# A change to a kernel

A Trainium2 kernel in raw Bass. Each change is traced through the code before it is run; then its result is given, and at the end why.

## The inputs

From the reference program:

~~~python
D_MODEL = 1024
BATCH = 1
SEQ = 512
DEPTH = 1
SB_HEADS = 16
SB_HEAD_DIM = 64
SB_WIDTH = SB_HEADS * SB_HEAD_DIM
RET_HEADS = 4
RET_QK_DIM = 256
RET_V_DIM = 2 * RET_QK_DIM
RET_QK_WIDTH = RET_HEADS * RET_QK_DIM
RET_V_WIDTH = RET_HEADS * RET_V_DIM
N_BRANCH = 2
BLOCK = 128
D_FF = -(-8 * D_MODEL // (3 * 256)) * 256
ROPE_BASE = 10000.0
EPS = 1e-6
N_MOD = 6
IN_SPLITS = (SB_WIDTH, 2 * SB_WIDTH, 3 * SB_WIDTH,
             3 * SB_WIDTH + RET_QK_WIDTH,
             3 * SB_WIDTH + 2 * RET_QK_WIDTH,
             3 * SB_WIDTH + 2 * RET_QK_WIDTH + RET_V_WIDTH,
             3 * SB_WIDTH + 2 * RET_QK_WIDTH + 2 * RET_V_WIDTH)
IN_WIDTH = 3 * SB_WIDTH + 2 * RET_QK_WIDTH + 2 * RET_V_WIDTH + N_BRANCH * D_MODEL
MEM_LEN = 256
MIX_WIDTH = D_MODEL
GDN_HEADS = 4
GDN_HEAD_DIM = 128
GDN_WIDTH = GDN_HEADS * GDN_HEAD_DIM
CFM_WIDTH = MIX_WIDTH - GDN_WIDTH
GDN_SHORT_CONV = 4
CHUNK = 64
CFM_KERNEL = 31
XATTN_HEADS = 4
D_FF_2 = 2816
FFN_CONV = 3
def setup_inputs(seed=0):
    out = dict(first_inputs(seed))
    for name, value in second_inputs(seed + 1).items():
        if name != "x":
            out[name + "_2"] = value
    return out
def setup_inputs(seed=0):
    import zlib
    import numpy as np
    out = dict(_drawn_inputs(seed))
    spreads = {}
    factors = {'g_norm1': 3.233,
     'b_branch': 8.0,
     'g_norm2': 3.221,
     'cfm_ln_b_2': 4.643,
     'ffn_conv_b_2': 3.966,
     'cfm_dw_b_2': 2.728}
    for name, (base, spread) in spreads.items():
        noise = np.random.default_rng([zlib.crc32(name.encode()), seed]).standard_normal(out[name].shape)
        drawn = base * np.exp(spread * noise) if base else spread * noise
        out[name] = jnp.asarray(drawn.astype(out[name].dtype))
    for name, factor in factors.items():
        out[name] = (out[name] * factor).astype(out[name].dtype)
    return out
~~~

## The kernel

This version passes the check below. Parts that the changes do not touch are left out, as marked.

~~~python
from contextlib import ExitStack, contextmanager
import numpy as np
import concourse.bass as bass
from concourse import mybir
F32 = mybir.dt.float32
F32R = mybir.dt.float32r
BF16 = mybir.dt.bfloat16
ALU = mybir.AluOpType
ACT = mybir.ActivationFunctionType
AX = mybir.AxisListType
P = 128
D = 1024
KT = D // P
T = 512
NB = T // P
EPS = 1e-6
UNIT = 1024
RING = 4
AHEAD = RING - 1
# ... lines 20 to 23 left out
RET_VT = 4
D_FF = 2816
FT = D_FF // P
N_MOD = 6
NEG = -1e30
MEM = 256
GDN_H = 4
CONV_G = 4
CONV_C = 31
CONV_F = 3
XH = 4
CFM_T = 4
# ... lines 36 to 43 left out
class At:
    def __init__(self, c, i=None, m=0):
        self.c, self.i, self.m = c, i, m
    def __add__(self, k):
        return At(self.c + k, self.i, self.m)
    def val(self):
        return self.c if self.i is None else self.i * self.m + self.c
    def slot(self, n):
        assert self.m % n == 0
        return self.c % n
    def div(self, n):
        assert self.m % n == 0
        return At(self.c // n, self.i, self.m // n)
class Count:
    def __init__(self, eng, sem):
        self.eng, self.sem, self.at = eng, sem, At(0)
    def own(self, ins):
        ins.then_inc(self.sem, 1)
        self.at = self.at + 1
        self.eng.wait_ge(self.sem, self.at.val())
    def next(self, n=1):
        self.at = self.at + n
        self.eng.wait_ge(self.sem, self.at.val())
    def skip(self, n=1):
        self.at = self.at + n
@contextmanager
def loop(eng, n, counts):
    start = [c.at.c for c, _ in counts]
    with eng.Fori(0, n) as i:
        for (c, per), s in zip(counts, start):
            c.at = At(s, i, per)
        yield i
        for (c, per), s in zip(counts, start):
            assert c.at.c == s + per, (str(c.sem), c.at.c - s, per)
    for (c, per), s in zip(counts, start):
        c.at = At(s + n * per)
# ... lines 80 to 84 left out
TILES = [
# ... lines 86 to 88 left out
AB, KVQ, GATE, CFM = 0, 1, 13, 17
LEVELS = 7
COLS = [
# ... lines 92 to 102 left out
U0, N_UNITS = starts(PHASES)
T0, _ = starts(TILES)
C0, N_COLS = starts(COLS)
# ... lines 106 to 126 left out
def build_program(nc, dram):
    ctx = ExitStack()
    with ctx:
# ... lines 130 to 138 left out
        def fixed(name, shape, dt=F32):
            return put(name, shape, dt)[0]
# ... lines 141 to 143 left out
        resid = fixed("resid", (P, KT, T))
        x_at = at[0]
        x_hi = fixed("x_hi", (P, KT, T), F32R)
        x_lo = fixed("x_lo", (P, KT, T), F32R)
        cols = fixed("cols", (P, N_COLS))
        small = fixed("small", (P, N_SMALL))
        mod = fixed("mod", (P, N_MOD * KT))
# ... lines 151 to 157 stand in the diff
        causal_b = fixed("causal_b", (P, P), BF16)
        halves = fixed("halves", (P, LEVELS, P), BF16)
        mask_b = fixed("mask_b", (P, P), BF16)
        rcol = fixed("rcol", (P, 32))
        spare = fixed("spare", (P, T))
        rs_sb = spare[:]
        norm_at = at[0]
        sqacc = fixed("sqacc", (P, T))
        sqt = fixed("sqt", (P, T))
        tn = fixed("tn", (P, 2, T))
        over = at[0]
        def overlay(start, *specs):
            out, o = [], start
            for name, shape, dt in specs:
                t, o = put(name, shape, dt, where=o)
                out.append(t)
            assert o <= nc.sbuf_usable_end, (specs, o - nc.sbuf_usable_end)
            return out, o
        gate_t = tn
        (ada0, adac0), _ = overlay(over, ("ada0", (P, 4, UNIT), F32), ("adac0", (P, 2, UNIT), F32))
# ... lines 178 to 194 left out
        (orh, orl, angles, adac, ada1), _ = overlay(
            o2, ("orh", (P, RET_VT, T), F32R), ("orl", (P, RET_VT, T), F32R),
            ("angles", (P, 2 * T), F32), ("adac", (P, UNIT), F32), ("ada1", (P, UNIT), F32))
        cos, sin = angles[:, 0:T], angles[:, T:2 * T]
        (m_hi,), _ = overlay(over, ("m_hi", (P, KT, T), F32R))
        (m_lo, mt), _ = overlay(o2, ("m_lo", (P, KT, T), F32R), ("mt", (P, 2, T), F32))
        (ht, h_hi, h_lo), _ = overlay(
            over, ("ht", (P, 2, T), F32), ("h_hi", (P, FT, T), F32R), ("h_lo", (P, FT, T), F32R))
        (qkvf, sgate, cfin, cfy, gb, gbt, egr, kb, kdec, vb), o3 = overlay(
            over, ("qkvf", (P, 12, T), F32), ("sgate", (P, GDN_H, T), F32), ("cfin", (P, CFM_T, T + CONV_C - 1), F32),
            ("cfy", (P, CFM_T, T), F32), ("gb", (P, T), F32), ("gbt", (P, NB, 64), F32), ("egr", (P, GDN_H, T), F32),
# ... lines 206 to 212 stand in the diff
        ngc, egc, bg, nega, egl = [gcols[:, n, :] for n in range(5)]
        abt = sgate[:, 0, :]
        (bt, xm, xt, dect), _ = overlay(x_at, *[(n, (P, NB, T), F32) for n in ("bt", "xm", "xt", "dect")])
        (memf, mem_hi, mem_lo, yv, kmt, vm, qx, px, pxt, xcols), _ = overlay(
            over, ("memf", (P, KT, MEM), F32), ("mem_hi", (P, KT, MEM), F32R), ("mem_lo", (P, KT, MEM), F32R),
            ("yv", (P, KT, T), F32), ("kmt", (P, KT, MEM), F32), ("vm", (P, 2, D), F32), ("qx", (P, KT, T), F32),
            ("px", (P, 2, NB, MEM), F32), ("pxt", (P, 2, 2 * T), F32), ("xcols", (P, 2, 3, NB), F32))
        (xo_hi, xo_lo, yv_o), _ = overlay(over, ("xo_hi", (P, KT, T), F32R), ("xo_lo", (P, KT, T), F32R),
                                          ("yv_o", (P, KT, T), F32))
        msq = qx[:, 0:4, :].rearrange("p k n -> p (k n)")
        ht2 = sqt
        (g_hi, g_lo), _ = overlay(over, ("g_hi", (P, FT, T), F32R), ("g_lo", (P, FT, T), F32R))
        (yv2,), _ = overlay(x_at, ("yv2", (P, KT, T), F32))
        acc = ctx.enter_context(nc.psum_tensor("acc", [P, 2 * T], F32))
        aux = ctx.enter_context(nc.psum_tensor("aux", [P, 6 * T], F32))
        rs = aux[:, 5 * T:6 * T]
        def bank(t):
            b = t.slot(2)
            return acc[:, b * T:(b + 1) * T]
# ... lines 232 to 234 left out
        hi_ready, lo_ready, unit_used = sem("hi_ready"), sem("lo_ready"), sem("unit_used")
        acc_free = [sem("acc_free0"), sem("acc_free1")]
        S = {n: sem(n) for n in (
            "dve_step", "act_step", "pool_step",
            "decay_free", "decay_loaded", "consts_loaded", "x_loaded", "tables_loaded", "consts_ready", "stored",
# ... lines 240 to 254 stand in the diff
            "cfn_ready", "osq_ready", "ostat_done", "on_ready", "gdn_over",
            "memsq_ready", "memstat_done", "memroot_ready", "memn_ready", "mem_hi_ready", "mem_ready",
            "km_ready", "vm_ready", "qx_ready", "xs_done", "xmax_ready", "px_ready", "pxn_ready", "px_turned",
            "pxt_ready", "xo_hi_ready", "xo_ready", "conv0_ready", "conv2_ready", "silu2_ready",
        )}
# ... lines 260 to 263 left out
        def _(sp_):
            def load(u):
                s = u.slot(RING)
                if u.i is not None or u.c >= RING:
                    sp_.wait_ge(lo_ready, (u + (1 - RING)).val())
                if u.i is None:
                    src = dram["weights"][u.c]
                else:
                    src = dram["weights"][bass.ds(u.val(), 1), :, :].rearrange("a p n -> (a p) n")
                sp_.dma_start(raw[s][:], src).then_inc(raw_loaded[s], 16)
            sp_.dma_start(cols[:], dram["cols"]).then_inc(S["consts_loaded"], 16)
            sp_.dma_start(small[:], dram["small"]).then_inc(S["consts_loaded"], 16)
            sp_.dma_start(halves[:], dram["halves"]).then_inc(S["consts_loaded"], 16)
            for n in range(16):
# ... lines 278 to 280 left out
                if n == 3:
                    sp_.dma_start(resid[:], dram["x"]).then_inc(S["x_loaded"], 16)
# ... lines 283 to 292 left out
            with sp_.Fori(0, RET_H) as i:
                for j in range(16):
                    if 6 <= j < 14:
                        n = At(2 * KT + j - 6, i, 8)
                        sp_.wait_ge(S["ada_used"], n.val())
# ... lines 298 to 307 left out
            sp_.wait_ge(S["x_ready"], X_MIX)
            sp_.dma_start(memf[:], dram["mem"]).then_inc(S["mem_loaded"], 16)
            load_units(U0["mix_out"] + 4, NU)
            for k in range(KT):
                sp_.wait_ge(S["resid_ready"], k + 1)
                sp_.dma_start(dram["out"][:, k, :], resid[:, k, :]).then_inc(S["stored"], 16)
            sp_.wait_ge(S["stored"], 16 * KT)
        @block.gpsimd
        def _(pool):
            step = Count(pool, S["pool_step"])
            rsq, used = Count(pool, S["rsq_ready"]), Count(pool, S["rsq_used"])
            def add_square(k):
# ... lines 320 to 322 left out
                if k == KT - 1:
                    pool.sem_inc(S["sq_ready"], 1)
# ... lines 325 to 328 left out
            def split_lo(u):
                s = u.slot(RING)
                pool.wait_ge(hi_ready, (u + 1).val())
                nc.gpsimd.tensor_tensor(w_lo[s][:], raw[s][:], w_hi[s][:].bitcast(F32),
                                        ALU.subtract).then_inc(lo_ready, 1)
            def split_units(first, end):
# ... lines 335 to 348 stand in the diff
                    pool.wait_ge(S["tap_ready"], m + 1)
                    tap_used.own(nc.gpsimd.tensor_tensor(cfy[:, n, :], cfy[:, n, :], tn[:, tap_used.at.c % 2, :],
                                                         ALU.add))
            pool.sem_inc(S["cf_pool"], 1)
            split_units(U0["mix_out"], U0["kv"])
# ... lines 354 to 364 left out
        def _(act):
            step = Count(act, S["act_step"])
            own = {n: Count(act, S[n]) for n in S}
            def f(out, in_, func=ACT.Copy, **kw):
                return nc.scalar.activation(out, in_, func, **kw)
            def split_hi(u):
                if u.i is None and u.c >= NU:
                    return
                s = u.slot(RING)
                act.wait_ge(raw_loaded[s], (u.div(RING).val() + 1) * 16)
                if u.i is not None or u.c >= RING:
                    act.wait_ge(unit_used, (u + (1 - RING)).val())
                f(w_hi[s][:], raw[s][:]).then_inc(hi_ready, 1)
            def root(scale):
                own["stat_ready"].next()
                own["root_ready"].own(f(rcol[:, 0:NB], rs[:, 0:NB], ACT.Sqrt, scale=scale, bias=eps[:, 0:1]))
            def norm_hi(shift):
                for k in range(KT):
                    own["normed"].next()
                    own["norm_hi"].own(f(x_hi[:, k, :], tn[:, k % 2, :], ACT.Identity,
                                         bias=mod[:, shift * KT + k:shift * KT + k + 1]))
# ... lines 386 to 395 left out
            def scaled_hi(gain):
                for k in range(KT):
                    scaled_tile(k, gain)
# ... lines 399 to 403 left out
            def normed_hi():
                for k in range(KT):
                    own["normed"].next()
                    own["norm_hi"].own(f(x_hi[:, k, :], tn[:, k % 2, :]))
# ... lines 408 to 418 left out
            for half in range(2):
                for j in range(4):
                    split_hi(At(4 * half + j + AHEAD))
                act.wait_ge(unit_used, 4 * half + 4)
# ... lines 423 to 427 left out
            def qk_tile(u, t, dst, scale):
                split_hi(u + AHEAD)
                act.wait_ge(unit_used, (u + 1).val())
# ... lines 431 to 447 left out
                    own["tile_done"].next()
# ... lines 449 to 469 left out
            def sb_gate(u, t, n, k):
                split_hi(u + AHEAD)
                act.wait_ge(unit_used, (u + 1).val())
                own["gate_ready"].own(f(gate_t[:, n, :], bank(t), ACT.Sigmoid,
                                        bias=cols[:, bass.ds(k + C0["b_branch"], 1)]))
                nc.scalar.sem_inc(acc_free[t.slot(2)], 1)
            sb_gate(At(U0["sb_out"]), At(23), 0, 0)
            own["tile_done"].next()
# ... lines 478 to 486 left out
            with loop(act, RET_H, [(own["rv_ready"], 4), (own["tile_done"], 8), (own["oraw_ready"], 4),
# ... lines 488 to 492 left out
                act.wait_ge(unit_used, (u0 + 8).val())
                for b in range(NB):
                    own["rv_ready"].own(f(rv[:, b, :], aux[:, (2 + b) * T:(3 + b) * T]))
                def gate(e):
                    split_hi(u0 + 8 + e + AHEAD)
                    act.wait_ge(unit_used, (u0 + 8 + e + 1).val())
                    own["gate_ready"].own(f(gate_t[:, e % 2, :], bank(At(e)), ACT.Silu))
                    nc.scalar.sem_inc(acc_free[e % 2], 1)
# ... lines 501 to 505 left out
                for e in range(RET_VT):
                    own["tile_done"].next()
                    own["oraw_ready"].own(f(oraw[:, e, :], bank(At(e))))
                    nc.scalar.sem_inc(acc_free[e % 2], 1)
# ... lines 510 to 516 left out
                own["tile_done"].skip(4)
                for j in range(4):
                    split_hi(u0 + 12 + j + AHEAD)
            with loop(act, 2, [(own["gate_ready"], 4), (own["merged_f"], 4), (own["merged_hi"], 4)]) as i:
                for n in range(4):
                    u = At(U0["merge"] + n, i, 4)
                    split_hi(u + AHEAD)
                    act.wait_ge(unit_used, (u + 1).val())
                    own["gate_ready"].own(f(gate_t[:, n % 2, :], bank(At(n)), ACT.Sigmoid,
                                            bias=cols[:, bass.ds(i * 4 + (C0["b_branch"] + KT + n), 1)]))
                    nc.scalar.sem_inc(acc_free[n % 2], 1)
# ... lines 528 to 535 left out
            with loop(act, FT // 2, [(own["gate_ready"], 2), (own["hidden_f"], 2), (own["hidden_hi"], 2)]) as i:
                for n in range(2):
                    u, t = At(U0["ff_in"] + 2 * n, i, 4), At(2 * n)
                    split_hi(u + AHEAD)
                    act.wait_ge(unit_used, (u + 1).val())
                    own["gate_ready"].own(f(gate_t[:, n, :], bank(t), ACT.Silu))
                    nc.scalar.sem_inc(acc_free[t.slot(2)], 1)
                    split_hi(u + 1 + AHEAD)
                    own["hidden_f"].next()
                    own["hidden_hi"].own(f(h_hi[:, bass.ds(i * 2 + n, 1), :].rearrange("p a n -> p (a n)"),
# ... lines 546 to 590 stand in the diff
                cfm_gate(n)
            own["gc_done"].next()
            own["egc_ready"].own(f(egc[:], aux[:, 4 * T + 32:4 * T + 48], ACT.Exp))
            cfm_gate(3)
            for j in range(25, 28):
# ... lines 596 to 601 left out
            def decays(c):
                b = 3 * (c % 2)
                own["gc_masked"].next()
                for h in range(GDN_H):
                    ins = f(dect[:, c, h * P:(h + 1) * P], aux[:, b * T + h * P:b * T + (h + 1) * P], ACT.Exp,
                            bias=ngc[:, c * 4 + h:c * 4 + h + 1])
# ... lines 608 to 613 left out
            def cfm_taps(m):
                for _ in range(min(m, len(taps))):
                    n, j = taps.pop(0)
                    x, w = cfin[:, n, j:j + T], cols[:, C0["cfm_conv"] + n * CONV_C + j:C0["cfm_conv"] + n * CONV_C + j + 1]
                    if j == 0:
                        own["tap_ready"].own(f(cfy[:, n, :], x, ACT.Identity, scale=w,
                                               bias=cols[:, C0["cfm_b"] + n:C0["cfm_b"] + n + 1]))
                        continue
                    if made[0] >= 2:
                        act.wait_ge(S["tap_used"], made[0] - 1)
# ... lines 624 to 628 left out
            act.wait_ge(S["cfin_ready"], CFM_T)
# ... lines 630 to 686 left out
            for n in range(KT):
                u, t = At(U0["kv"] + n), At(T0["kv"] + n)
                split_hi(u + AHEAD)
                act.wait_ge(unit_used, (u + 1).val())
# ... lines 691 to 694 left out
            for half in range(2):
# ... lines 696 to 701 left out
                act.wait_ge(unit_used, U0["kv"] + 12 + 4 * half)
# ... lines 703 to 707 left out
            XSC = (KT // XH * P) ** -0.5
            def exps(h):
                own["xmax_ready"].next()
                for t in range(NB):
                    ins = f(px[:, h % 2, t, :], aux[:, (h % 2) * 2 * T + t * MEM:(h % 2) * 2 * T + (t + 1) * MEM], ACT.Exp,
                            scale=XSC, bias=xcols[:, h % 2, 0, t:t + 1], accum_out=xcols[:, h % 2, 1, t:t + 1])
                    (step if t < NB - 1 else own["px_ready"]).own(ins)
            own["tile_done"].skip(6)
# ... lines 716 to 723 left out
                    own["tile_done"].next()
# ... lines 725 to 731 left out
            with loop(act, FT // 2, [(own["conv0_ready"], 4), (own["conv2_ready"], 4), (own["silu2_ready"], 2),
                                     (own["hidden_f"], 2), (own["hidden_hi"], 2)]) as i:
                def first_tap(n, m):
                    u, t = At(U0["up"] + 2 * n + m, i, 4), At(T0["up"] + 2 * n + m, i, 4)
                    split_hi(u + AHEAD)
                    act.wait_ge(unit_used, (u + 1).val())
# ... lines 738 to 752 left out
        def _(dve):
# ... lines 754 to 758 left out
            def free(t):
                V.sem_inc(acc_free[t.slot(2)], 1)
            def at_tile(buf, k):
                return buf[:, bass.ds(k, 1), :].rearrange("p a n -> p (a n)")
            def take_rs():
                own["rs_ready"].next()
                step.own(V.tensor_copy(rs_sb, rs))
            def evict(dst, t, end=None):
                (end or step).own(V.tensor_tensor(dst, bank(t), rs_sb, ALU.mult))
                free(t)
# ... lines 769 to 775 stand in the diff
            ready.own(V.tensor_scalar(mask_b[:], sm["keep"], -NEG, NEG, ALU.mult, ALU.add))
            ready.own(V.tensor_scalar(causal_b[:], sm["tri"], -NEG, NEG, ALU.mult, ALU.add))
            def ada(w, dst, k):
                c = c_act[:, k:k + 1]
                if k == 0:
                    return V.tensor_scalar(dst[:], w, c, None, ALU.mult)
                return V.scalar_tensor_tensor(dst[:], w, c, dst[:], ALU.mult, ALU.add)
            def invert():
                own["root_ready"].next()
                own["recip_ready"].own(V.reciprocal(rcol[:, 0:NB], rcol[:, 0:NB]))
# ... lines 786 to 798 left out
            def norm(gain, shift):
                own["rs_ready"].next()
                def low(k):
                    own["norm_hi"].next()
                    own["x_ready"].own(V.scalar_tensor_tensor(x_lo[:, k, :], tn[:, k % 2, :], shift[:, k:k + 1],
                                                              x_hi[:, k, :].bitcast(F32), ALU.add, ALU.subtract))
                for k in range(KT):
                    own["normed"].own(V.scalar_tensor_tensor(tn[:, k % 2, :], resid[:, k, :], gain[:, k:k + 1], rs,
                                                             ALU.mult, ALU.mult))
# ... lines 808 to 823 left out
            def pair(t, first, p, last=False):
# ... lines 825 to 832 left out
                def low(h):
                    own["sp_hi_ready"].next()
                    own["sp_split"].own(V.tensor_tensor(sp_lo[h][:], sp[h][:], sp_hi[h][:].bitcast(F32), ALU.subtract))
# ... lines 836 to 896 left out
            own["tile_done"].skip(PAIRS)
            own["sq_ready"].skip(1)
            with loop(dve, RET_H, [(own["recip_ready"], 1), (own["rs_ready"], 1), (step, 10 + 3 + 6 + 1 + 1 + 16), (own["qk_rot"], 2), (own["ada_used"], 8), (own["ada1_loaded"], 16 * KT),
# ... lines 900 to 909 left out
                for j in range(NB):
                    a, w = TRI_AT[j], TRI_W[j]
                    ins = V.tensor_tensor(rsc[:, a:a + w], aux[:, a:a + w], decay[:, 0:w], ALU.mult)
                    (step if j < NB - 1 else own["rsc_ready"]).own(ins)
                V.sem_inc(S["decay_free"], 1)
# ... lines 915 to 929 left out
                own["tile_done"].skip(RET_VT)
                take_rs()
                for n in range(KT):
                    if n % 2 == 0:
                        own["tile_done"].next()
                    else:
                        dve.wait_ge(unit_used, (u0 + 12 + n // 2 + 1).val())
# ... lines 937 to 950 left out
            def residual(t, k, gate, last=None):
                r = at_tile(resid, k)
                step.own(V.scalar_tensor_tensor(r, bank(t), mod[:, bass.ds(k + gate * KT, 1)], r, ALU.mult, ALU.add))
                free(t)
                step.own(V.tensor_tensor(sqt[:], r, r, ALU.mult))
                step.own(V.tensor_tensor(sqacc[:], sqacc[:], sqt[:], ALU.add))
            step.own(V.memset(sqacc[:], 0.0))
            with loop(dve, 2, [(step, 12)]) as i:
                for n in range(4):
                    dve.wait_ge(unit_used, At(U0["out"] + n + 1, i, 4).val())
                    residual(At(n), i * 4 + n, 2)
            V.sem_inc(S["sq_ready"], 1)
# ... lines 963 to 965 left out
            with loop(dve, FT // 2, [(own["gate_ready"], 2), (own["hidden_f"], 2), (own["hidden_hi"], 2),
                                     (own["hidden"], 2)]) as i:
                for n in range(2):
                    u, t = At(U0["ff_in"] + 2 * n + 1, i, 4), At(2 * n + 1)
                    own["gate_ready"].next()
                    dve.wait_ge(unit_used, (u + 1).val())
                    own["hidden_f"].own(V.tensor_tensor(ht[:, n, :], bank(t), gate_t[:, n, :], ALU.mult))
                    free(t)
# ... lines 974 to 990 stand in the diff
                return x.rearrange("p (h n) -> p h n", h=GDN_H)
            def spread(x):
                return x.rearrange("p (h a) -> p h a", a=1).broadcast_to([P, GDN_H, P])
            def repeat(x):
# ... lines 995 to 1003 stand in the diff
                def low(k):
                    own["norm_hi"].next()
                    own["x_ready"].own(V.scalar_tensor_tensor(x_lo[:, k, :], resid[:, k, :], x_gain[:, k:k + 1],
                                                              x_hi[:, k, :].bitcast(F32), ALU.mult, ALU.subtract))
                for k in range(KT):
                    if y is None:
                        own["res_ready"].own(V.scalar_tensor_tensor(resid[:, k, :], resid[:, k, :], gain[:, k:k + 1], rs,
                                                                    ALU.mult, ALU.mult))
                    else:
                        step.own(V.scalar_tensor_tensor(y[:, k, :], y[:, k, :], gain[:, k:k + 1], rs, ALU.mult, ALU.mult))
                        own["res_ready"].own(V.tensor_tensor(resid[:, k, :], resid[:, k, :], y[:, k, :], ALU.add))
                    if k:
                        low(k - 1)
                low(KT - 1)
                own["sq_ready"].skip()
                invert()
                take_rs()
            def normed_residual(y, gain, x_gain):
# ... lines 1022 to 1024 left out
                    own["res_ready"].own(V.tensor_tensor(resid[:, k, :], resid[:, k, :], y[:, k, :], ALU.add))
# ... lines 1026 to 1028 left out
                def low(k):
                    own["norm_hi"].next()
                    own["x_ready"].own(V.tensor_tensor(x_lo[:, k, :], tn[:, k % 2, :], x_hi[:, k, :].bitcast(F32),
                                                       ALU.subtract))
                for k in range(KT):
                    own["normed"].own(V.scalar_tensor_tensor(tn[:, k % 2, :], resid[:, k, :], x_gain[:, k:k + 1], rs,
                                                             ALU.mult, ALU.mult))
# ... lines 1036 to 1079 stand in the diff
            own["hs_ready"].next()
            own["k_normed"].own(V.tensor_tensor(flat(kf), flat(kf), aux[:, 0:4 * T], ALU.mult))
            own["gb_turned"].next()
            own["gbt_ready"].own(V.tensor_copy(gbt[:], aux[:, 4 * T:5 * T].rearrange("p (c n) -> p c n", c=NB)[:, :, 0:64]))
            cfm_in(1)
            own["hs_ready"].next()
            own["q_normed"].own(V.scalar_tensor_tensor(flat(qf), flat(qf), P ** -0.5, aux[:, 0:4 * T], ALU.mult, ALU.mult))
# ... lines 1087 to 1093 left out
            def cfm_taps(m):
                for _ in range(min(m, len(taps))):
                    n, j = taps.pop(0)
                    if (n, j) == (CFM_T - 1, CFM_SHARED):
                        dve.wait_ge(S["tap_used"], CFM_SHARED - 1)
# ... lines 1099 to 1106 left out
                own["kb_ready"].own(V.tensor_tensor(kb[:].rearrange("p (h n) -> p h n", h=GDN_H)[:, :, c * P:(c + 1) * P],
                                                    kf[:, :, c * P:(c + 1) * P], heads(aux[:, b * T:(b + 1) * T]), ALU.mult))
# ... lines 1109 to 1160 left out
            for c in range(NB):
                if c + 1 < NB:
                    after, add = state[c % 2], aux[:, 4 * T:5 * T]
# ... lines 1164 to 1184 left out
            def low(k, src):
                own["norm_hi"].next()
                own["x_ready"].own(V.tensor_tensor(x_lo[:, k, :], src, x_hi[:, k, :].bitcast(F32), ALU.subtract))
# ... lines 1188 to 1211 left out
                V.sem_inc(S["sq_ready"], 1)
# ... lines 1213 to 1216 left out
                sublayer_tile(At(T0["mix_out"] + n), yv[:, n, :])
# ... lines 1218 to 1254 left out
            own["tile_done"].skip(KT)
# ... lines 1256 to 1285 left out
                    own["hidden_f"].own(V.tensor_tensor(ht2[:], tn[:, 0, :], tn[:, 1, :], ALU.mult))
                    own["hidden_hi"].next()
                    own["hidden"].own(V.tensor_tensor(at_tile(g_lo, i * 2 + n), ht2[:], at_tile(g_hi, i * 2 + n).bitcast(F32),
                                                      ALU.subtract))
            step.own(V.memset(sqacc[:], 0.0))
            with loop(dve, 2, [(step, 12), (own["tile_done"], 3)]) as i:
                for n in range(4):
                    if n < 3:
                        own["tile_done"].next()
# ... lines 1295 to 1302 left out
                own["resid_ready"].own(V.tensor_tensor(resid[:, k, :], resid[:, k, :], yv2[:, k, :], ALU.add))
        @block.tensor
        def _(pe):
# ... lines 1306 to 1331 left out
            def lead(phase, t0, hi, lo, ready, between=None):
                u, t = At(U0[phase]), At(t0)
                pair_tiles(u, t, hi, lo, ready)
                if between:
                    between()
                tile(u + 2, t + 2, hi, lo)
                tile(u + 3, t + 3, hi, lo)
# ... lines 1339 to 1364 left out
            def spread(at_, col, blocks=NB):
                for b in range(blocks):
                    m = M(aux[:, at_ + b * P:at_ + (b + 1) * P], rcol[:, col + b:col + b + 1].broadcast_to([P, P]), ident,
                          start=True, stop=True)
                return m
# ... lines 1370 to 1376 left out
            def stat_spread():
                stat()
                spread_rs()
# ... lines 1380 to 1391 left out
            token_tiles(At(0), (0, 1, 2, 3), ready=own["x_ready"])
# ... lines 1393 to 1407 left out
                m.then_inc(S["tile_done"], 1)
# ... lines 1409 to 1461 left out
            with loop(pe, RET_H, [(own["qk_rot"], 2), (own["rv_ready"], 4), (own["rsc_ready"], 1), (own["sq_ready"], 1), (own["recip_ready"], 1),
                                  (own["ada_used"], 8), (own["or_ready"], 4)]) as i:
                u0, t0 = At(U0["ret"], i, 16), At(t_ret, i, 20)
# ... lines 1465 to 1478 left out
                for e in range(RET_VT):
# ... lines 1480 to 1485 left out
                    m.then_inc(S["tile_done"], 1)
# ... lines 1487 to 1492 left out
                def project(n, e):
                    wh, wl = weights(u0 + 12 + n // 2)
                    at_, t = (n % 2) * RET_VT + e, t0 + 12 + n
                    m = three(bank(t), wt(wh, at_), wt(wl, at_), orh[:, e, :], orl[:, e, :], e == 0, e == RET_VT - 1)
                    if e == RET_VT - 1:
                        m.then_inc(unit_used if n % 2 else S["tile_done"], 1)
                wait_bank(t0 + 12)
                wait_bank(t0 + 13)
# ... lines 1501 to 1504 left out
                for n in range(2, KT):
                    wait_bank(t0 + 12 + n)
# ... lines 1507 to 1518 left out
            def down(phase, t0, hi, lo):
# ... lines 1520 to 1522 left out
                with pe.Fori(0, 2) as i:
                    for n in range(4):
                        t = At(t0 + n, i, 4)
                        wait_bank(t)
                        for k in range(FT):
                            if n == 0 and k >= FT - 2:
                                pe.wait_ge(S["hidden"], (done + (k + 3 - FT)).val())
                            at_ = n * FT + k
# ... lines 1531 to 1535 left out
                            if at_ == 4 * FT - 1:
                                weights(u + 1)
                                m.then_inc(unit_used, 2)
                            elif at_ % KT == KT - 1:
                                m.then_inc(unit_used, 1)
# ... lines 1541 to 1550 stand in the diff
                    tile(At(U0["gdn_in"] + KVQ + 4 + n, i, 4), At(T0["gdn_in"] + KVQ + 4 + n, i, 4), x_hi, x_lo)
            for n in range(GDN_H):
                tile(g0 + GATE + n, t0 + GATE + n, x_hi, x_lo)
            def head_sums(at_, src):
                for h in range(GDN_H):
                    m = column_sums(at_ + h * NB, [src[:, h * T:(h + 1) * T]])
                return m
            def head_spread(col):
                for h in range(GDN_H):
                    m = spread(h * T, col + h * NB)
                m.then_inc(S["hs_ready"], 1)
# ... lines 1562 to 1569 left out
            head_sums(4 * T + 16, vb).then_inc(S["gstat_done"], 1)
# ... lines 1571 to 1581 left out
            M(aux[:, 4 * T + 32:4 * T + 48], tri, gbt[:, :, 0:GDN_H], start=True, stop=True).then_inc(S["gc_done"], 1)
            cfm_pair(2)
            cfm_pair(3)
            def rows(c):
# ... lines 1586 to 1589 left out
                m.then_inc(S["gc_row"], 1)
# ... lines 1591 to 1593 left out
                m.then_inc(S["beta_row"], 1)
# ... lines 1595 to 1598 left out
            def lower(c):
                b = 3 * (c % 2)
                own["egr_ready"].next()
                for h in range(GDN_H):
                    m = M(aux[:, b * T + h * P:b * T + (h + 1) * P], ident_b[:], causal_b[:], start=False, stop=True,
                          skip_group_check=True)
                m.then_inc(S["gc_masked"], 1)
                own["kb_ready"].next()
                for h in range(GDN_H):
                    at_ = slice(h * T + c * P, h * T + (c + 1) * P)
# ... lines 1609 to 1714 left out
            pair_tiles(u, t, x_hi, x_lo, own["x_ready"])
# ... lines 1716 to 1763 left out
                    m.then_inc(S["tile_done"], 1)
# ... lines 1765 to 1868 left out
def kernel(**inputs):
# ... lines 1870 to 1873 left out
    dram = {n: nc.dram_tensor(f"in_{n}", a.shape, mybir.dt.from_np(a.dtype), kind="ExternalInput").ap()
            for n, a in arrays.items()}
    dram["out"] = nc.dram_tensor("out", (P, KT, T), F32, kind="ExternalOutput").ap()
# ... lines 1877 to 1880 left out
~~~

## The check

Each version is built for the chip and then run in the instruction-level simulator with its race detector on. The run must end, and the outputs must be finite and agree with the reference within bounds. A version can fail by a data race, a semaphore race, a deadlock, NaN or inf, wrong values, a read of memory that it has not written, or a refusal by the build. The simulator fills memory that was never written with NaN and refuses most reads of bytes that still belong to an earlier tile. The race detector takes semaphore waits and drains, with what follows from them, as order. Queue order serves between TensorE's matmuls and transposes, except in the row-tile case below; on another engine it does not order a compute instruction's write after an earlier compute instruction's read, whatever the distance. It also counts as data races, when nothing orders them, two engines on one PSUM bank and 32-partition quadrant, reads included; two matmuls from different row tiles of one tiling mode into one bank and quadrant; and two Pool instructions in which different Q7 cores both read or both write the same 16 partitions, the cores being counted from each operand's start partition. A wait on an engine's compute instruction covers its earlier compute instructions. Most reads of SBUF or PSUM bytes last written under another tensor's name are refused, padding included.

## Change 1, to the kernel above

~~~diff
--- before.py
+++ after.py
@@ -151,7 +151,8 @@
         gain1 = fixed("gain1", (P, KT))
         gain2 = fixed("gain2", (P, KT))
         c_act = fixed("c_act", (P, KT))
-        eps = fixed("eps", (P, 1))
+        eps = fixed("eps", (P, 2))
+        two_sums = fixed("two_sums", (P, KT + 1))
         negtri_r = fixed("negtri_r", (P, P), F32R)
         negone_r = fixed("negone_r", (P, P), F32R)
         ident_b = fixed("ident_b", (P, P), BF16)
@@ -206,7 +207,7 @@
             ("kb", (P, GDN_H * T), F32), ("kdec", (P, GDN_H * T), F32), ("vb", (P, GDN_H * T), F32))
         (solve, gcols), _ = overlay(o3, ("solve", (P, 4, T), F32), ("gcols", (P, 5, 16), F32))
         kf, vf, qf = qkvf[:, 0:4, :], qkvf[:, 4:8, :], qkvf[:, 8:12, :]
-        (cin, abx), _ = overlay(o3, ("cin", (P, 2, T + CONV_G - 1), F32), ("abx", (P, T), F32))
+        (abx,), _ = overlay(o3, ("abx", (P, T), F32))
         att = [sqt, spare]
         state = [sqacc[:], gb[:]]
         bm = [solve[:, 2, :], solve[:, 3, :], gb[:]]
@@ -240,15 +241,15 @@
             "ada0_loaded0", "ada0_loaded1", "ada0_loaded2", "ada0_loaded3", "ada1_loaded", "ada_used",
             "ada_ready", "c_ready_act",
             "sq_ready", "stat_ready", "root_ready", "recip_ready", "rs_ready", "res_ready", "rsq_ready", "rsq_used",
-            "hs_ready", "hrecip_ready", "glogit_ready", "tap_ready", "tap_used", "normed", "norm_hi", "x_ready",
+            "hs_ready", "hrecip_ready", "tap_ready", "tap_used", "normed", "norm_hi", "x_ready",
             "v_ready", "z_ready", "log_ready", "sp_ready", "sp_hi_ready", "sp_split",
             "log_a_ready", "prob_ready", "qk_hi_ready", "qk_ready", "vp_ready", "tile_done", "osb_hi_ready", "osb_ready",
             "gate_ready", "msb_ready", "qk_rot", "rv_ready", "rsc_done", "rsc_ready", "oraw_ready",
             "oprod_ready", "orh_ready", "or_ready", "merged_f", "merged_hi", "merged",
-            "resid_ready", "hidden_f", "hidden_hi", "hidden",
+            "resid_ready", "gb_clear", "hidden_f", "hidden_hi", "hidden",
             "mem_loaded", "nega_ready", "ab_ready", "gb_ready", "gb_turned", "gbt_ready", "gc_done", "egc_ready", "gc_seen",
-            "conv_ready", "kvq_ready", "gsq_ready", "gstat_done", "groot_ready", "k_normed", "q_normed",
-            "sgate_ready", "cfin_ready", "gc_row", "egr_ready", "gc_masked", "dec_ready", "beta_row", "kb_ready",
+            "tap_made", "conv_ready", "kvq_ready", "gsq_ready", "gstat_done", "groot_ready", "k_normed", "q_normed",
+            "cfin_ready", "gc_row", "egr_ready", "gc_masked", "dec_ready", "beta_row", "kb_ready",
             "kk_done", "xt_ready", "x_turned", "x_first", "kv_turned", "kv_token", "bm_ready", "zz_done", "zs_ready",
             "xz_done", "x_upd", "qk_done", "at_ready", "wt_done", "nwt_ready", "vnew_done", "vnew_ready", "o_done",
             "o_ready", "s_done", "s_ready", "qe_ready", "cf_pool", "cf_dve", "cfsum_done", "cfc_ready", "cfsq_ready",
@@ -335,14 +336,13 @@
                 with pool.Fori(0, (end - first) // RING) as i:
                     for j in range(RING):
                         split_lo(At(first + j, i, RING))
-            split_units(0, U0["gdn_in"])
+            split_units(0, U0["mix_out"])
             def next_phase(first, end):
                 for j in range(AHEAD):
                     split_lo(At(first + j))
                 add_squares()
                 split_lo(At(first + AHEAD))
                 split_units(first + RING, end)
-            next_phase(U0["gdn_in"], U0["mix_out"])
             tap_used = Count(pool, S["tap_used"])
             for m, (n, j) in enumerate(POOL_TAPS):
                 if j:
@@ -546,45 +546,54 @@
                                            ht[:, n, :]))
             for u in range(U0["ff_out"], U0["ff_out"] + 24):
                 split_hi(At(u + AHEAD))
-            root(1.0 / D)
-            own["nega_ready"].own(f(nega[0:GDN_H, 0:1], cols[0:GDN_H, C0["a_log"]:C0["a_log"] + 1], ACT.Exp))
+                if u == U0["ff_out"] + 8:
+                    own["nega_ready"].own(f(nega[0:GDN_H, 0:1], cols[0:GDN_H, C0["a_log"]:C0["a_log"] + 1], ACT.Exp))
+            nc.scalar.preload_act_table_set("sqrt_and_others")
+            own["res_ready"].next()
+            f(sqt[:], resid[:, KT - 1, :], ACT.Square).then_inc(S["sq_ready"], 1)
+            own["stat_ready"].next()
+            step.own(f(rcol[:, 0:NB], rs[:, 1:2 * NB:2], ACT.Sqrt, scale=1.0 / D, bias=eps[:, 1:2]))
+            own["root_ready"].own(f(rcol[:, NB:2 * NB], rs[:, 0:2 * NB:2], ACT.Sqrt, scale=1.0 / D, bias=eps[:, 0:1]))
             norm_g = [cols[:, C0["norm_g"] + n * KT:C0["norm_g"] + (n + 1) * KT] for n in range(6)]
-            scaled_hi(norm_g[0])
-            root(1.0 / D)
+            normed_hi()
             g0, t0 = At(U0["gdn_in"]), At(T0["gdn_in"])
             def free(t):
                 nc.scalar.sem_inc(acc_free[t.slot(2)], 1)
             for j in range(2):
                 split_hi(g0 + j + AHEAD)
-            own["glogit_ready"].next()
-            dt = cols[0:GDN_H, C0["dt_bias"]:C0["dt_bias"] + 1]
-            step.own(f(gb[32:32 + GDN_H, :], tn[32:32 + GDN_H, 1, :], ACT.Sigmoid))
-            step.own(f(abx[0:GDN_H, :], tn[0:GDN_H, 1, :], ACT.Identity, bias=dt))
-            step.own(f(abt[0:GDN_H, :], tn[0:GDN_H, 1, :], ACT.Abs, bias=dt))
+            act.wait_ge(unit_used, U0["gdn_in"] + 1)
+            dt, logits = cols[0:GDN_H, C0["dt_bias"]:C0["dt_bias"] + 1], bank(t0)
+            own["gb_clear"].next()
+            step.own(f(gb[32:32 + GDN_H, :], logits[32:32 + GDN_H, :], ACT.Sigmoid))
+            step.own(f(abx[0:GDN_H, :], logits[0:GDN_H, :], ACT.Identity, bias=dt))
+            step.own(f(abt[0:GDN_H, :], logits[0:GDN_H, :], ACT.Abs, bias=dt))
+            free(t0)
             step.own(f(abt[0:GDN_H, :], abt[0:GDN_H, :], ACT.Exp, scale=-1.0))
             own["ab_ready"].own(f(abt[0:GDN_H, :], abt[0:GDN_H, :], ACT.Ln, bias=1.0))
-            nc.scalar.sem_inc(S["kvq_ready"], 2)
-            own["kvq_ready"].skip(2)
-            with loop(act, 3, [(own["conv_ready"], 4), (own["kvq_ready"], 4)]) as i:
-                for n in range(4):
-                    split_hi(At(U0["gdn_in"] + 1 + KVQ + n + AHEAD, i, 4))
-                    own["conv_ready"].next()
-                    own["kvq_ready"].own(f(qkvf[:, bass.ds(i * 4 + n, 1), :].rearrange("p a n -> p (a n)"),
-                                           tn[:, n % 2, :], ACT.Silu))
+            def last_tap(u, t, y, k):
+                act.wait_ge(unit_used, (u + 1).val())
+                own["tap_made"].own(f(y, bank(t), scale=cols[:, C0["gdn_conv"] + (k + 1) * CONV_G - 1:C0["gdn_conv"] + (k + 1) * CONV_G]))
+            for k in range(3 * GDN_H):
+                split_hi(g0 + KVQ + k + 1 + AHEAD)
+                last_tap(g0 + KVQ + k, t0 + KVQ + k, qkvf[:, k, :], k)
+                own["conv_ready"].next()
+                own["kvq_ready"].own(f(qkvf[:, k, :], qkvf[:, k, :], ACT.Silu))
             def flat(x):
                 return x.rearrange("p k n -> p (k n)")
             own["gsq_ready"].own(f(kdec[:], flat(kf), ACT.Square))
             own["gsq_ready"].own(f(vb[:], flat(qf), ACT.Square))
             for n in range(GDN_H):
                 split_hi(g0 + GATE + n + 1 + AHEAD)
-                own["glogit_ready"].next()
-                own["sgate_ready"].own(f(sgate[:, n, :], tn[:, n % 2, :], ACT.Silu))
+                act.wait_ge(unit_used, U0["gdn_in"] + GATE + n + 1)
+                step.own(f(sgate[:, n, :], bank(t0 + GATE + n), ACT.Silu))
+                free(t0 + GATE + n)
             own["gstat_done"].next()
             own["groot_ready"].own(f(rcol[:], aux[:, 4 * T:4 * T + 32], ACT.Sqrt, bias=eps[:, 0:1]))
             def cfm_gate(n):
                 split_hi(g0 + CFM + 2 * n + 1 + AHEAD)
-                own["glogit_ready"].next()
-                own["gate_ready"].own(f(gate_t[:, n % 2, :], gate_t[:, n % 2, :], ACT.Sigmoid))
+                act.wait_ge(unit_used, U0["gdn_in"] + CFM + 2 * n + 1)
+                own["gate_ready"].own(f(gate_t[:, n % 2, :], bank(t0 + CFM + 2 * n), ACT.Sigmoid))
+                free(t0 + CFM + 2 * n)
                 if n < 3:
                     split_hi(g0 + CFM + 2 * n + 2 + AHEAD)
             for n in range(3):
@@ -769,7 +778,8 @@
             dve.wait_ge(S["consts_loaded"], 48)
             sm = {n: small[:, SM0[n]:SM0[n] + P] for n, _ in SMALL}
             ready = own["consts_ready"]
-            ready.own(V.memset(eps[:], EPS))
+            step.own(V.memset(eps[:, 0:1], EPS))
+            ready.own(V.memset(eps[:, 1:2], EPS * EPS))
             ready.own(V.tensor_copy(negtri_r[:], sm["neg_tri"]))
             ready.own(V.tensor_scalar(negone_r[:], sm["ones"], -1.0, None, ALU.mult))
             ready.own(V.tensor_copy(ident_b[:], sm["ident"]))
@@ -974,17 +984,34 @@
                     own["hidden_hi"].next()
                     own["hidden"].own(V.tensor_tensor(at_tile(h_lo, i * 2 + n), ht[:, n, :],
                                                       at_tile(h_hi, i * 2 + n).bitcast(F32), ALU.subtract))
-            step.own(V.memset(sqacc[:], 0.0))
-            with loop(dve, 2, [(step, 12), (own["tile_done"], 3)]) as i:
-                for n in range(4):
-                    if n < 3:
-                        own["tile_done"].next()
+            g_f = cols[:, C0["g_final"]:C0["g_final"] + KT]
+            step.own(V.tensor_tensor(two_sums[:, 0:KT], g_f, g_f, ALU.mult))
+            step.own(V.tensor_scalar(two_sums[:, 0:KT], two_sums[:, 0:KT], EPS, None, ALU.add))
+            step.own(V.memset(two_sums[:, KT:KT + 1], 1.0))
+            step.own(V.tensor_tensor(gain1[:], g_f, cols[:, C0["norm_g"]:C0["norm_g"] + KT], ALU.mult))
+            for n in range(KT):
+                r = resid[:, n, :]
+                if n % 4 < 3:
+                    own["tile_done"].next()
+                else:
+                    dve.wait_ge(unit_used, U0["ff_out"] + 12 * (n // 4 + 1))
+                last = n == KT - 1
+                (own["res_ready"] if last else step).own(V.scalar_tensor_tensor(r, bank(At(n)), mod[:, 5 * KT + n:5 * KT + n + 1],
+                                                                             r, ALU.mult, ALU.add))
+                free(At(n))
+                if n == 0:
+                    step.own(V.tensor_tensor(sqacc[:], r, r, ALU.mult))
+                    step.own(V.tensor_scalar(spare[:], sqacc[:], two_sums[:, 0:1], None, ALU.mult))
+                elif not last:
+                    step.own(V.tensor_tensor(sqt[:], r, r, ALU.mult))
+                    step.own(V.scalar_tensor_tensor(spare[:], sqt[:], two_sums[:, n:n + 1], spare[:], ALU.mult, ALU.add))
+                    if n < KT - 2:
+                        step.own(V.tensor_tensor(sqacc[:], sqacc[:], sqt[:], ALU.add))
                     else:
-                        dve.wait_ge(unit_used, At(U0["ff_out"] + 12, i, 12).val())
-                    residual(At(n), i * 4 + n, 5)
-            V.sem_inc(S["sq_ready"], 1)
-            own["sq_ready"].skip()
-            invert()
+                        V.tensor_tensor(sqacc[:], sqacc[:], sqt[:], ALU.add).then_inc(S["sq_ready"], 1)
+                        own["sq_ready"].skip(2)
+            own["root_ready"].next()
+            own["recip_ready"].own(V.reciprocal(rcol[:, 0:2 * NB], rcol[:, 0:2 * NB]))
             def param(name, k=0, n=1):
                 return cols[:, C0[name] + k:C0[name] + k + n]
             def heads(x):
@@ -995,9 +1022,6 @@
                 return x.rearrange("p (a n) -> p a n", a=1).broadcast_to([P, GDN_H, P])
             def flat(x):
                 return x.rearrange("p k n -> p (k n)")
-            step.own(V.memset(gb[:], 0.0))
-            step.own(V.memset(cin[:, :, 0:CONV_G - 1], 0.0))
-            step.own(V.memset(cfin[:, :, 0:CONV_C - 1], 0.0))
             norm_g = [param("norm_g", n * KT, KT) for n in range(6)]
             def next_residual(y, gain, x_gain):
                 own["rs_ready"].next()
@@ -1036,44 +1060,46 @@
                     if k:
                         low(k - 1)
                 low(KT - 1)
-            next_residual(None, param("g_final", 0, KT), norm_g[0])
+            def low(k):
+                own["norm_hi"].next()
+                own["x_ready"].own(V.tensor_tensor(x_lo[:, k, :], tn[:, k % 2, :], x_hi[:, k, :].bitcast(F32), ALU.subtract))
+            own["rs_ready"].next()
+            for k in range(KT):
+                own["normed"].own(V.scalar_tensor_tensor(tn[:, k % 2, :], resid[:, k, :], gain1[:, k:k + 1], rs,
+                                                         ALU.mult, ALU.mult))
+                if k:
+                    low(k - 1)
+            low(KT - 1)
             own["nega_ready"].next()
             step.own(V.tensor_scalar(nega[0:GDN_H, 0:1], nega[0:GDN_H, 0:1], -1.0, None, ALU.mult))
+            own["gb_clear"].own(V.memset(gb[:], 0.0))
+            step.own(V.memset(cfin[:, :, 0:CONV_C - 1], 0.0))
             g0, t0 = At(U0["gdn_in"]), At(T0["gdn_in"])
-            evict(tn[:, 1, :], t0, own["glogit_ready"])
+            own["rs_ready"].next()
+            def final_norm(k):
+                r = resid[:, k, :]
+                step.own(V.scalar_tensor_tensor(r, r, param("g_final", k), aux[:, 4 * T:5 * T], ALU.mult, ALU.mult))
+            for k in range(2):
+                final_norm(k)
             own["ab_ready"].next()
             step.own(V.scalar_tensor_tensor(abx[0:GDN_H, :], abx[0:GDN_H, :], 0.0, abt[0:GDN_H, :], ALU.max, ALU.add))
             own["gb_ready"].own(V.tensor_scalar(gb[0:GDN_H, :], abx[0:GDN_H, :], nega[0:GDN_H, 0:1], None, ALU.mult))
-            with loop(dve, 3, [(step, 16), (own["conv_ready"], 4)]) as i:
-                for n in range(4):
-                    dve.wait_ge(unit_used, At(U0["gdn_in"] + KVQ + n + 1, i, 4).val())
-                    evict(cin[:, n % 2, CONV_G - 1:], At(T0["gdn_in"] + KVQ + n, i, 4))
-                    dve.wait_ge(S["kvq_ready"], At(n + 1, i, 4).val())
-                    y = tn[:, n % 2, :]
-                    for j in range(CONV_G):
-                        w = cols[:, bass.ds(i * 16 + (C0["gdn_conv"] + n * CONV_G + j), 1)]
-                        x = cin[:, n % 2, j:j + T]
-                        if j == 0:
-                            ins = V.tensor_scalar(y, x, w, None, ALU.mult)
-                        else:
-                            ins = V.scalar_tensor_tensor(y, x, w, y, ALU.mult, ALU.add)
-                        (step if j < CONV_G - 1 else own["conv_ready"]).own(ins)
-            dve.wait_ge(S["kvq_ready"], 2 + 12)
-            for n in range(GDN_H):
-                dve.wait_ge(unit_used, U0["gdn_in"] + GATE + n + 1)
-                if n >= 2:
-                    own["sgate_ready"].next()
-                evict(tn[:, n % 2, :], t0 + GATE + n, own["glogit_ready"])
-            own["sgate_ready"].next(2)
+            for k in range(3 * GDN_H):
+                t, y = t0 + KVQ + k, qkvf[:, k, :]
+                own["tap_made"].next()
+                for d in range(1, CONV_G):
+                    w = param("gdn_conv", k * CONV_G + CONV_G - 1 - d)
+                    ins = V.scalar_tensor_tensor(y[:, d:], bank(t)[:, 0:T - d], w, y[:, d:], ALU.mult, ALU.add)
+                    (step if d < CONV_G - 1 else own["conv_ready"]).own(ins)
+                free(t)
+                if k % 2:
+                    final_norm(k // 2 + 2)
             def cfm_in(n):
                 u, t = g0 + CFM + 2 * n, t0 + CFM + 2 * n
-                dve.wait_ge(unit_used, (u + 1).val())
-                evict(gate_t[:, n % 2, :], t, own["glogit_ready"])
                 dve.wait_ge(unit_used, (u + 2).val() if n < 3 else U0["gdn_in"] + 28)
-                y = cfin[:, n, CONV_C - 1:]
-                evict(y, t + 1)
                 own["gate_ready"].next()
-                own["cfin_ready"].own(V.tensor_tensor(y, y, gate_t[:, n % 2, :], ALU.mult))
+                own["cfin_ready"].own(V.tensor_tensor(cfin[:, n, CONV_C - 1:], bank(t + 1), gate_t[:, n % 2, :], ALU.mult))
+                free(t + 1)
             own["groot_ready"].next()
             own["hrecip_ready"].own(V.reciprocal(rcol[:], rcol[:]))
             cfm_in(0)
@@ -1541,10 +1567,22 @@
                             elif k == FT - 1:
                                 m.then_inc(S["tile_done"], 1)
             down("ff_out", t_ret + 96 + 2 * FT, h_hi, h_lo)
-            stat_spread()
+            def two_stats():
+                own["sq_ready"].next(2)
+                for k, (src, w, n) in enumerate(((sqacc, two_sums[:, KT:KT + 1], 0), (spare, two_sums[:, KT:KT + 1], 1),
+                                                 (sqt, two_sums[:, KT:KT + 1], 0), (sqt, two_sums[:, KT - 1:KT], 1))):
+                    for b in range(NB):
+                        at_ = 5 * T + 2 * b + n
+                        m = M(aux[:, at_:at_ + 1], src[:, b * P:(b + 1) * P], w, start=k == 0 and b == 0,
+                              stop=k >= 2, skip_group_check=True)
+                m.then_inc(S["stat_ready"], 1)
+            two_stats()
+            own["recip_ready"].next()
+            spread(5 * T, 0).then_inc(S["rs_ready"], 1)
+            spread(4 * T, NB).then_inc(S["rs_ready"], 1)
             g0, t0 = At(U0["gdn_in"]), At(T0["gdn_in"])
             tri = small[:, SM0["tri"]:SM0["tri"] + P]
-            lead("gdn_in", T0["gdn_in"], x_hi, x_lo, own["x_ready"], stat_spread)
+            lead("gdn_in", T0["gdn_in"], x_hi, x_lo, own["x_ready"])
             tile(g0 + 4, t0 + 4, x_hi, x_lo)
             with pe.Fori(0, 2) as i:
                 for n in range(4):
~~~

### Trace

1. The diff in order.
 - `eps` becomes (P, 2), and `two_sums` (P, 9) is new.
 - `cin` is dropped; `abx` sits at `o3`.
 - Semaphores: `glogit_ready` and `sgate_ready` go; `gb_clear` and `tap_made` come.
 - Pool: the `gdn_in` `next_phase` goes, with its squares.
 - ACT: one `Square` into `sqt`, two `Sqrt`s, `normed_hi()`, and logits, last tap, gates read straight from `bank(t)`.
 - DVE startup: `eps[:, 1:2]` is set to EPS².
 - DVE: unrolled ff_out residual with two sums, one reciprocal of 8 columns, `gain1` rewritten, a `normed` pass, `final_norm` calls reading `aux[:, 4 * T:5 * T]`, conv taps in `qkvf`, a shorter `cfm_in`.
 - PE: `two_stats`, `spread(5 * T, 0)`, `spread(4 * T, NB)`, and no `stat_spread` in `lead`.

2. Is the merged norm the same function? With m = mean(r²) and s = 1/sqrt(m+eps), the second norm's scale times s is 1/sqrt(mean(r²g²) + eps(m+eps)) = 1/sqrt(mean(r²(g²+eps)) + eps²). `two_sums[:, 0:KT]` holds g²+eps and `eps[:, 1:2]` holds EPS². `gain1` = g·norm_g. The values agree.

3. Do the columns match? `two_stats` writes column 5T+2b+n: n=0 unweighted, n=1 weighted. Tile 7's square enters by `sqt`, with the ones column for n=0 and `two_sums[:, KT-1:KT]` for n=1. ACT takes `rs[:, 1:2*NB:2]` (weighted, eps²) into rcol 0..3 and the even columns into rcol 4..7. `spread(5 * T, 0)` gives the merged scale, `spread(4 * T, NB)` gives s. The only `start` is k=0, b=0. By the Trainium skill's PSUM page that clears the bank's bits on the written quadrants; the seven other first columns then overwrite, and k=2 and 3 add. This is sound.

4. Can ACT overwrite `sqt` while DVE still reads it? At n=6 the last reader is `V.tensor_tensor(sqacc[:], sqacc[:], sqt[:], ALU.add).then_inc(S["sq_ready"], 1)`, with no wait. ACT waits `res_ready`, an increment of DVE's later n=7 instruction, and a wait covers that engine's earlier instructions. `spare` was finished by its own step before the `sqacc` add. PE's `next(2)` needs both increments, so either arrival order serves. Closed.

5. Counts. `sq_ready`: before, one from DVE and one from Pool; now one DVE, one ACT; DVE skips 2, PE takes 2. `rs_ready`: PE 2, DVE 2. `norm_hi` 8, `x_ready` 8, `normed` 8 on both sides. `tile_done`: n=0,1,2,4,5,6 gives 6, as 2×3 before; n=3 and 7 wait for ff_out+12 and +24. The inner workings of `scaled_tile` are left out; nothing printed gives a mismatch.

6. Conv taps. Trip k=0: ACT waits for unit KVQ+1, writes all of `qkvf[:, 0, :]` with weight column 3, and increments `tap_made`. DVE adds d=1,2,3 with weight columns 2,1,0 onto `y[:, d:]`, reading the same bank, then frees it. ACT's Silu waits `conv_ready`, and only afterwards comes its tap for k=1. ACT and DVE therefore alternate, and PE writes the other bank. Trips k=6 and k=11 have the same shape. All of y is written before it is read, so dropping the padding is valid.

7. AB tile and gates. ACT waits `gb_clear` before writing gb rows 32..35, and frees t0 after the third read. `cfm_gate(2)` rewrites `gate_t[:, 0, :]`, last read by `cfm_in(0)`. Could it be early? It waits for unit CFM+4, whose tile 21 follows tile 20 on PE; tile 20 needs tile 18's free, which DVE sends after the `cfin_ready` own of `cfm_in(0)`. Closed. `cfm_gate(3)` closes through tiles 22 and 20.

8. `final_norm` reads PSUM aux columns 4T..5T, one whole bank. The calls: k=0,1 before `ab_ready`; then conv trips k=1,3,5,7,9,11 call final_norm(2)…(7). In the last trip the DVE order is: d=3 increments `conv_ready` (12th), `free(t)` for tile 12, then `final_norm(7)`, which reads the bank. Who writes that bank next, and does it wait for this read?

9. The next writers are the head sums: `head_sums(4 * T + 16, vb).then_inc(S["gstat_done"], 1)`, in columns that ACT takes as `aux[:, 4 * T:4 * T + 32]`. Their source `vb` is ready after ACT's two `gsq_ready` squares, which follow the 12th Silu and so need the 12th `conv_ready`. That increment precedes final_norm(7). No printed wait carries final_norm(7)'s completion there.

10. Does a bank free supply it? Gate tiles are 13..16. Tile 14 needs tile 12's free, sent by DVE before final_norm(7) issues. Tile 15 needs tile 13's free and tile 16 needs tile 14's, both from ACT. A CFM tile's free from DVE comes in `cfm_in`, after `own["groot_ready"].next()`, and groot needs `gstat_done`, which follows the head sums. So between final_norm(7) and that wait DVE gives only its own `dve_step` increment.

11. Could left-out PE lines close it? Lines 1562 to 1569 may wait on named events, but every printed DVE event after final_norm(7) other than `dve_step` lies beyond groot and would be circular. Pool and SP work from weight semaphores, which carry no later DVE event. final_norm(6), in trip 9, is covered by the later `conv_ready` increments; only the eighth call is exposed. Before the change, DVE worked from the `spare` copy of rs and read nothing in bank 4 at this point.

12. Weighing. On time, two 2048-wide squares on ACT probably let the read finish first, so values may come out right. The detector goes by order, though: DVE reading and PE writing the same PSUM bytes, in one bank and all four quadrants, with no semaphore path. That is present on every schedule and ranks first; sums, counts and taps all hold. The forecast is a data race between `final_norm(7)` and the head sums in aux bank 4.

Verdict before the run: it fails with a data race (chance of passing: 10 in 100).

### Result

The version failed with a data race.

~~~text
RaceCondition: Single-core race (core 0)
WRITE(gcols_130) without proper synchronization with prior op READ(h_lo_118) which is PE instruction #4965, but this WRITE is only synchronized with PE instructions through #4960.
Prior Instruction I-8204 :  PE Matmult out=[dt.float32@acc_set:[[1024, 128], [1, 512]]] in=[dt.float32r@h_lo_118_set+10752:[[11264, 128], [1, 512]], dt.float32r@w_hi0_53_set+128:[[1024, 128], [1, 128]]] start_tensor_calc=False stop_tensor_calc=False tile_size=(128, 128) tile_position=(0, 0) 
Current Instruction I-1946 : ACT Activation out=[dt.float32@gcols_130_set+48:[[80, 4], [1, 1]]] in=[dt.float32@cols_64_set+337:[[515, 4], [1, 1]], 0, 1, 0] func=ActivationFunctionType.Exp  update:S[nega_ready]++1
~~~

## Trying a fix

The message sets ACT's write I-1946, the `Exp` into `nega`, against PE's read #4965 of `h_lo`; the write is ordered only behind PE #4960. Offset 48 in `gcols` is column block 3, `nega`, and `gcols` overlays `h_lo`. Before the change, `root(1.0 / D)` made ACT wait for `stat_ready`, after `ff_out`. The line `if u == U0["ff_out"] + 8:` now issues the `Exp` amid those matmuls. The early `Exp` needs bytes that PE is not reading: its own `a_log` column in `cols` serves, without new space; moving it behind `stat_ready` would undo the early table use. The trace's steps 8 to 11 hold too: `final_norm(7)` follows the twelfth `conv_ready` and tile 12's `free(t)`, likely the last DVE events ordering the head sums. Moving it ahead of the twelfth `conv_ready` orders it before them.

~~~diff
--- before.py
+++ after.py
@@ -213,4 +213,5 @@
         bm = [solve[:, 2, :], solve[:, 3, :], gb[:]]
         ngc, egc, bg, nega, egl = [gcols[:, n, :] for n in range(5)]
+        nega = cols[:, C0["a_log"]:C0["a_log"] + 1]
         abt = sgate[:, 0, :]
         (bt, xm, xt, dect), _ = overlay(x_at, *[(n, (P, NB, T), F32) for n in ("bt", "xm", "xt", "dect")])
@@ -1087,4 +1088,6 @@
             for k in range(3 * GDN_H):
                 t, y = t0 + KVQ + k, qkvf[:, k, :]
+                if k % 2:
+                    final_norm(k // 2 + 2)
                 own["tap_made"].next()
                 for d in range(1, CONV_G):
@@ -1093,6 +1096,4 @@
                     (step if d < CONV_G - 1 else own["conv_ready"]).own(ins)
                 free(t)
-                if k % 2:
-                    final_norm(k // 2 + 2)
             def cfm_in(n):
                 u, t = g0 + CFM + 2 * n, t0 + CFM + 2 * n
~~~

The `Exp` and DVE's negation now work in place, ordered by `nega_ready`, on four values of `cols` that only one other printed line reads, DVE's `gb_ready` one, behind the negation. Each `final_norm` completes before its trip's `conv_ready`, so the twelfth covers the last read of aux bank 4 through ACT's squares. No count or space total changes. The risk is a left-out reader of `a_log` or `nega`, a head sum that starts earlier than supposed, or another fault hidden behind the first; these weigh little. Chance of passing: 83 in 100.

The patched version passed the check.

The pass confirms that the `Exp` no longer collides with `h_lo`; the patched version was not run on a chip. Writing in place in `cols` cures that fault and keeps the early `Exp`, at the price of the loaded `a_log` values. The hunk that moves `final_norm` rests on a guess at left-out lines 1562 to 1569, and no run tested it alone.

## Why change 1 failed

The rule, from the check, is that a write to bytes which another engine still reads must be ordered behind the last read by semaphore waits or drains, or by what follows from them. By the printed shapes, without padding, `nega` lies at `over` + 93856, inside `h_lo`'s 49152 to 94208, at k=21, column 424. A chip would be harmed too: later matmuls read k=21 again and would take exp(a_log) in four partitions.

The trace in hindsight. The outcome was reached by a wrong cause. Step 1's ACT line, "one `Square` into `sqt`, two `Sqrt`s", leaves out the moved `nega` Exp, and no later step asks which bytes `nega` holds. Step 12 is false where it says that the race of `final_norm(7)` "ranks first": the run stopped in ff_out, before any gdn_in tile. The race of steps 8 to 11 was never reported; it rests partly on left-out lines 1562 to 1569. The patched version puts `final_norm(7)` before the twelfth `conv_ready`, so its pass leaves open whether the failing version would also have been stopped there.

To carry over. When an instruction is moved earlier across a phase, add up the overlay address of its output and find the last reader of those bytes under the older name, here `h_lo` until `down` ends, then check that a wait before the new position covers that reader.
